# A change to a kernel

A Trainium2 kernel in raw Bass for eight cores. Each change is traced through the code before it is run; then its result is given, and at the end why.

## The inputs

From the reference program:

~~~python
D_MODEL = 1024
BATCH = 8
SEQ = 2048
DEPTH = 1
DEC_BATCH = 16
DEC_SEQ = 16
PAST_LEN = 4096
CHUNK = 64
MIX_WIDTH = D_MODEL
RET_WIDTH = MIX_WIDTH // 2
HG_WIDTH = MIX_WIDTH - RET_WIDTH
RET_HEADS = 4
RET_DK = RET_WIDTH // RET_HEADS
RET_DV = RET_WIDTH // RET_HEADS
HG_HEADS = 4
HG_DK = HG_WIDTH // HG_HEADS
HG_DV = HG_WIDTH // HG_HEADS
IN_WIDTH = 4 * RET_WIDTH + 4 * HG_WIDTH
ROPE_THETA = 10000.0
EPS = 1e-6
kernel_name = "hybrid_retention_hgrn2_stream_step"
def setup_inputs(seed: int = 0) -> dict:
    key = jax.random.key(seed)
    ks = jax.random.split(key, 9)
    x_prompt = jax.random.normal(ks[0], (BATCH, SEQ, D_MODEL), jnp.float32)
    x_sample = jax.random.normal(ks[1], (DEC_BATCH, DEC_SEQ, D_MODEL), jnp.float32)
    state_ret = 0.5 * jax.random.normal(ks[2], (DEPTH, DEC_BATCH, RET_HEADS, RET_DK, RET_DV), jnp.float32)
    state_hgrn = 0.3 * jax.random.normal(ks[3], (DEPTH, DEC_BATCH, HG_HEADS, HG_DK, HG_DV), jnp.float32)
    w_in = jax.random.normal(ks[4], (DEPTH, D_MODEL, IN_WIDTH), jnp.float32) * D_MODEL ** -0.5
    w_out = jax.random.normal(ks[5], (DEPTH, MIX_WIDTH, D_MODEL), jnp.float32) * MIX_WIDTH ** -0.5
    g_pre = 1.0 + 0.05 * jax.random.normal(ks[6], (DEPTH, D_MODEL), jnp.float32)
    g_post = 1.0 + 0.05 * jax.random.normal(ks[7], (DEPTH, D_MODEL), jnp.float32)
    lower_bounds = 0.1 * jax.random.normal(ks[8], (DEPTH + 1, HG_WIDTH), jnp.float32)
    return {"x_prompt": x_prompt, "x_sample": x_sample, "state_ret": state_ret, "state_hgrn": state_hgrn,
            "w_in": w_in, "w_out": w_out, "g_pre": g_pre, "g_post": g_post, "lower_bounds": lower_bounds}
~~~

## The kernel

This version passes the check below. Parts that the changes do not touch are left out, as marked.

~~~python
import sys
import numpy as np
from contextlib import ExitStack
import concourse.bass as bass
import concourse.mybir as mybir
from concourse.bass_utils import run_bass_kernel_spmd
F32 = mybir.dt.float32
BF16 = mybir.dt.bfloat16
ALU = mybir.AluOpType
AF = mybir.ActivationFunctionType
PE, ACT, DVE, POOL, SP = "pe", "act", "dve", "pool", "sp"
ENGS = (PE, ACT, DVE, POOL, SP)
D_MODEL = 1024
SEQ = 2048
DEC_SEQ = 16
PAST_LEN = 4096
EPS = 1e-6
N_CORES = 8
N_BANKS = 8
DMA_RATE = 310.0
DMA_RATE_0 = 230.0
HW_SHARE = 0.45
TR_SHARE = 0.08
class Bank:
    def __init__(self, reserve):
        self.reserve = reserve
        self.idx = 0
class Net:
    def __init__(self):
        self.t = 0.0
        self.queues = ([], [])
        self.coming = []
    def issue(self, t, soft, nbytes, op, tr):
        self.coming.append([max(t, self.t), 0 if soft else 1, float(nbytes), op, tr])
        self.coming.sort(key=lambda x: x[0])
# ... lines 36 to 68 left out
class Sched:
    def __init__(self):
        self.ops = []
        self.last_w = {}
        self.readers = {}
        self.jitter = None
    def op(self, eng, fn, reads=(), writes=(), dma_key=None, deps=()):
        oid = len(self.ops)
        d = set(deps)
        for b in reads:
            w = self.last_w.get(b)
            if w is not None:
                d.add(w)
        for b in writes:
            w = self.last_w.get(b)
            if w is not None:
                d.add(w)
            d.update(self.readers.get(b, ()))
        d.discard(oid)
        self.ops.append(dict(eng=eng, fn=fn, deps=d, dma_key=dma_key, sig=False, sem=None, val=0, line=sys._getframe(1).f_lineno,
                             writes=tuple(writes), banks=[b for b in dict.fromkeys(tuple(reads) + tuple(writes)) if isinstance(b, Bank)]))
        for b in reads:
            self.readers.setdefault(b, []).append(oid)
        for b in writes:
            self.last_w[b] = oid
            self.readers[b] = []
        return oid
    def estimate_costs(self):
        class _Ins:
            def then_inc(self, *a, **k):
                return self
        class _Fake:
            def __init__(self, eng):
                self.eng = eng
                self.cost = 0.0
                self.lat = 0.0
                self.port = False
                self.nbytes = 0
# ... lines 107 to 139 left out
                        nsb = sum(1 for a_ in ins_ if not a_.tensor.name.startswith("bank"))
                        if nsb == 2 or (nsb == 1 and len(ins_) == 1 and name in ("tensor_copy", "tensor_scalar") and
                                        ins_[0].dtype == F32 and not out.tensor.name.startswith("bank")):
# ... lines 143 to 177 left out
    def bank(self, reserve=0):
        v = Bank(reserve)
        return v
    def list_schedule(self):
# ... lines 182 to 204 left out
        for i, o in enumerate(ops):
            prio[i] += o.get("boost", 0.0)
        if self.jitter is not None:
            noise = np.random.RandomState(self.jitter[0]).uniform(-1.0, 1.0, n) * self.jitter[1]
            for i in range(n):
                prio[i] += float(noise[i])
        XLAT = 110.0
        WIN = 300.0
# ... lines 213 to 218 left out
        for i, o in enumerate(ops):
            if ndeps[i] == 0:
                avail[o["eng"]].append(i)
        free_t = {e: 900.0 for e in ENGS}
        cold, port_free = 0.0, 0.0
# ... lines 224 to 226 left out
        def free_bank(v):
            fr = [k for k in range(N_BANKS) if held[k] is None or left[held[k]] == 0]
            if len(fr) <= v.reserve:
                return None
            return min(fr, key=lambda k: (free_at[k], k))
        def landed(until):
            out = net.advance(until)
            for i, t in out:
                o = ops[i]
                t += o["lat"]
                o["t_land"] = t
                for sx in succ[i]:
                    ready_t[sx] = max(ready_t[sx], t + XLAT)
                    ndeps[sx] -= 1
                    if ndeps[sx] == 0:
                        avail[ops[sx]["eng"]].append(sx)
            return len(out)
        while done < n:
# ... lines 245 to 299 left out
            if o["port"]:
                port_free = fin + 40.0
            order[e].append(i)
            done += 1
            dlat = o["lat"]
# ... lines 305 to 313 left out
            for sx in succ[i]:
# ... lines 315 to 318 left out
                if ndeps[sx] == 0:
                    avail[ops[sx]["eng"]].append(sx)
        landed(1e9)
        self.est_makespan = max(max(free_t.values()), max(o.get("t_land", 0.0) for o in ops))
        return order
    def add_fillers(self, order, filler):
# ... lines 325 to 327 left out
        for i, o in enumerate(ops):
            for v in o["banks"]:
                users.setdefault(v, []).append(i)
        held = [None] * N_BANKS
        new = []
        prev_fin = ops[dep_op]["t_fin"] + 400.0
        nfill = [0]
        def put(cnt, deps, k):
            for _ in range(cnt):
                new.append(len(ops))
                ops.append(dict(eng=PE, fn=lambda e: fn(e, k), deps=deps, dma_key=None, sig=False, sem=None, val=0, line=0,
                                writes=(), banks=[], cost=fdur, lat=0.0, nbytes=0))
                nfill[0] += 1
        def done_at(d):
            return ops[d]["t_land"] if ops[d]["dma_key"] is not None else ops[d]["t_fin"]
        def idle_bank(t):
            best = None
            for k in range(N_BANKS):
                u = users[held[k]] if held[k] is not None else []
                f = max([done_at(d) for d in u], default=0.0)
                if f + 300.0 < t and (best is None or f < best[0]):
                    best = (f, k, u)
            return best
        for i in order[PE]:
            o = ops[i]
            gap = o["t_start"] - prev_fin
            if o["t_start"] < t_max:
                if gap > gap_min:
                    bk = idle_bank(prev_fin)
                    if bk is not None:
                        put(int((gap - margin) / fdur), {dep_op} | set(bk[2]), bk[1])
            elif gap > late_min:
                bk = idle_bank(prev_fin)
                if bk is not None:
                    chain = []
                    d = i
                    while True:
# ... lines 365 to 368 left out
                        if done_at(d) < prev_fin:
                            break
                        chain.append(d)
                    put(burst, {dep_op} | set(bk[2]), bk[1])
                    for d in reversed(chain[1:]):
                        put(burst, {dep_op, d} | set(bk[2]), bk[1])
            prev_fin = max(prev_fin, o["t_fin"])
            if o["allocs"] is not None:
                held[o["allocs"].idx] = o["allocs"]
            new.append(i)
        order[PE] = new
        self.n_fillers = nfill[0]
        return order
    def emit(self, nc, stack, reorder=True, filler=None):
# ... lines 383 to 402 left out
        esem = {e: stack.enter_context(nc.semaphore("sem_" + e)) for e in (PE, ACT, DVE, POOL)}
        dsem, dcount = {}, {}
        ecount = {e: 0 for e in ENGS}
        for i, o in enumerate(ops):
            if o["dma_key"] is not None:
                k = o["dma_key"]
                if k not in dsem:
                    dsem[k] = stack.enter_context(nc.semaphore("dsem%d" % len(dsem)))
# ... lines 411 to 440 left out
        def _(e):
            run(e, PE)
        @block.scalar
        def _(e):
            run(e, ACT)
        @block.vector
        def _(e):
            run(e, DVE)
        @block.gpsimd
        def _(e):
            run(e, POOL)
        @block.sync
        def _(e):
            run(e, SP)
def rsl(start, n):
    stop = start - n
    return slice(start, stop if stop >= 0 else None, -1)
def build_nc(limit=None, marks=None):
    nc = bass.Bass("TRN2", target_bir_lowering=False)
    def din(name, shape):
        return nc.dram_tensor(name, list(shape), F32, kind="ExternalInput").ap()
    def dout(name, shape):
        return nc.dram_tensor(name, list(shape), F32, kind="ExternalOutput").ap()
# ... lines 464 to 475 left out
    gl = din("gl", [128, 2, 4])
    yp = dout("yp", [SEQ, D_MODEL])
    ys = dout("ys", [2 * DEC_SEQ, D_MODEL])
    nrp = dout("nrp", [4, 128, 128])
    nhp = dout("nhp", [4, 128, 128])
    nrs = dout("nrs", [2, 4, 128, 128])
    nhs = dout("nhs", [2, 4, 128, 128])
    with ExitStack() as st:
        def sb(name, shape, dt):
            return st.enter_context(nc.sbuf_tensor(name, list(shape), dt))
        LS = 48
        NSLOT = 4
        CW = 129
        Wi = sb("Wi", [128, 8, 4096], BF16)
        Wo = sb("Wo", [128, 8, 1024], BF16)
        gpre = sb("gpre", [128, 1024], F32)
        gpost = sb("gpost", [128, 1024], F32)
        NROT, NQT, NQK = 3, 1, 3
        rot = [sb("rot%d" % i, [128, 192], F32) for i in range(NROT)]
# ... lines 495 to 502 left out
        xs = [sb("xs%d" % i, [128, 1024], F32) for i in range(2)]
        xr = [sb("xr%d" % i, [128, 1024], F32) for i in range(2)]
        xbf = [sb("xbf%d" % i, [128, 1024], BF16) for i in range(2)]
        mhalf = sb("mhalf", [128, 4], F32)
        ssx = sb("ssx", [128, 4], F32)
        rsx = sb("rsx", [128, 4], F32)
        xTs = [sb("xT%d" % i, [128, 8, 512], BF16) for i in range(2)]
        tA = [sb("tA%d" % i, [128, 512], F32) for i in range(2)]
        tB = [sb("tB%d" % i, [128, 512], F32) for i in range(2)]
        NF = 2
# ... lines 513 to 523 left out
        V = [sb("V%d" % i, [128, 1024], BF16) for i in range(NSLOT)]
        gate = [sb("gate%d" % i, [128, 1024], BF16) for i in range(NSLOT)]
        Kth = sb("Kth", [128, 512], BF16)
        AT = sb("AT", [128, 8, 128], BF16)
# ... lines 528 to 532 left out
        ogT = sb("ogT", [128, 8, 128], BF16)
        ss2 = sb("ss2", [128, 2], F32)
        rs2 = sb("rs2", [128, 1], F32)
        psum = [st.enter_context(nc.psum_tensor("bank%d" % i, [128, 512], F32)) for i in range(N_BANKS)]
        def pb(v):
            return psum[v.idx]
        def pbb(v):
            return psum[v.idx][:].bitcast(BF16)
        S = Sched()
        stores = []
        late_dma = []
        warm = sb("warm", [128, 1], F32)
        S.op(DVE, lambda e: e.memset(warm[:], 0.0), writes=["warm"])
        S.op(ACT, lambda e: e.activation(out=warm[:], in_=warm[:], func=AF.Tanh), reads=["warm"], writes=["warm"])
        S.op(POOL, lambda e: e.memset(ident[:], 1.0), writes=["ident"])
# ... lines 548 to 571 left out
        for i in range(NF):
            S.op(POOL, lambda e, i=i: e.memset(fG[i][:, :, CW - 1:CW], 1.0), writes=[("fG", i)])
        gid = S.op(SP, lambda e: e.dma_start(out=gpre[:], in_=g_pre), writes=["gpre"], dma_key="gpre")
        S.ops[gid]["boost"] = 19.5e6
        late_dma.append(S.op(SP, lambda e: e.dma_start(out=gpost[:], in_=g_post), writes=["gpost"], dma_key="gpost"))
        S.op(SP, lambda e: e.dma_start(out=tkT[:], in_=tk), writes=["tk"], dma_key="tk")
        S.op(SP, lambda e: e.dma_start(out=glT[:], in_=gl), writes=["glT"], dma_key="glT")
        S.op(SP, lambda e: e.dma_start(out=lbt[:], in_=lbs.rearrange("p (r h) -> p r h", r=2)), writes=["lbt"], dma_key="lbt")
        LBC = ["lbc0", "lbc1"]
        class Blk:
            pass
        def prompt_block(b):
            k = Blk()
            k.b, k.par, k.L, k.rows, k.nt, k.nch, k.cw, k.cl, k.ti, k.ns = b, b % 2, 128, 128, 512, 4, CW, 128, 0, 4
            k.xT = xTs[k.par]
            k.QT, k.KT = QTh[k.par], KTh[k.par]
            k.sample = False
            return k
        def sample_block():
            k = Blk()
            k.b, k.par, k.L, k.rows, k.nt, k.nch, k.cw, k.cl, k.ti, k.ns = 4, 0, 16, LS, LS, 2, 17, 16, 1, 1
            k.xT = xTs[0]
            k.QT, k.KT = QTh[0], KTh[0]
            k.sample = True
            return k
        nA = [0]
        first_norms = []
        def stage_A(k, j):
            i = nA[0]
            nA[0] += 1
            slot = i % 2
            L = k.rows
            xbuf, xkey = xs[slot], ("xs", slot)
            if i in (2, 3):
                xbuf, xkey = xr[slot], ("xr", slot)
            if k.sample:
                S.op(POOL, lambda e: e.memset(xbuf[0:LS, :], 0.0), writes=[xkey])
                S.op(SP, lambda e: e.dma_start(out=xbuf[0:16, :], in_=xsm[0:16, :]), writes=[xkey], dma_key=("xsm", 0))
                S.op(SP, lambda e: e.dma_start(out=xbuf[32:48, :], in_=xsm[16:32, :]), writes=[xkey], dma_key=("xsm", 1))
            else:
                t0 = (k.b * 4 + j) * 128
                xid = S.op(SP, lambda e: e.dma_start(out=xbuf[:], in_=xp[t0:t0 + 128, :]), writes=[xkey], dma_key=xkey)
                if i < 4:
                    S.ops[xid]["boost"] = 20e6 - 1e6 * i
                elif i < 6:
                    S.ops[xid]["deps"].add(S.last_w[('Wi', 5, 3)])
            n0 = len(S.ops)
            junk, jk = (xbf[slot], [("xbf", slot)]) if i >= 4 else (gate[i], [("gate", i, 0), ("gate", i, 512)])
            sq = i % 4
            S.op(ACT, lambda e: e.activation(out=junk[0:L, :], in_=xbuf[0:L, :], func=AF.Square, scale=1.0 / 32,
# ... lines 622 to 626 left out
            S.op(POOL, lambda e: e.tensor_tensor(out=rsx[0:L, sq:sq + 1], in0=ssx[0:L, sq:sq + 1],
                                                 in1=mhalf[0:L, 0:1], op=ALU.pow),
                 reads=[("ssx", sq), "mhalf"], writes=[("rsx", sq)])
            S.op(DVE, lambda e: e.scalar_tensor_tensor(out=xbf[slot][0:L, :], in0=xbuf[0:L, :], scalar=rsx[0:L, sq:sq + 1],
                                                       in1=gpre[0:L, :], op0=ALU.mult, op1=ALU.mult),
                 reads=[xkey, ("rsx", sq), "gpre"], writes=[("xbf", slot)])
            if i == 3:
                first_norms.append(len(S.ops) - 1)
            if (k.b >= 2 and not k.sample):
                S.op(SP, lambda e: e.dma_start_transpose(out=k.xT[:, :, j * 128:(j + 1) * 128], in_=xbf[slot][:, :]),
                     reads=[("xbf", slot)], writes=[("xT", k.par, j)], dma_key=("xtr", slot))
            else:
                T = S.bank()
                def tr(e):
                    ins = None
                    for kc in range(8):
                        ins = e.transpose(out=pbb(T)[:, kc * L:(kc + 1) * L], in_=xbf[slot][0:L, kc * 128:(kc + 1) * 128],
                                          identity=ident[0:L, 0:L])
                    return ins
                S.op(PE, tr, reads=[("xbf", slot), "ident"], writes=[T, ("xT", k.par, j)])
                S.op(ACT, lambda e: e.activation(out=k.xT[:, :, j * 128:j * 128 + L],
                                                 in_=pbb(T)[:, 0:8 * L].rearrange("p (k l) -> p k l", k=8), func=AF.Copy),
# ... lines 649 to 652 left out
        def WK(seg, q0=0, q1=4, nm="Wi"):
            return [(nm, seg, q) for q in range(q0, q1)]
        def proj_fm(k, col0, seg, claim):
            v = S.bank(reserve=RESP)
            nt = k.nt
            def mm(e):
                ins = None
                for kc in range(8):
                    ins = e.matmul(pb(v)[:, 0:nt], lhsT=Wi[:, kc, col0:col0 + 128], rhs=k.xT[:, kc, 0:nt],
                                   start=(kc == 0), stop=(kc == 7))
                return ins
            S.op(PE, mm, reads=WK(seg) + [("xT", k.par, j) for j in range(k.ns)], writes=[v] + claim)
            return v
        def proj_tm(k, j, seg, claim):
            v = S.bank(reserve=RESP)
            L = k.rows
            parts = 4 if (not k.sample and k.b == 0 and seg < 2) else 1
            for q in range(parts):
                k0, k1 = q * 8 // parts, (q + 1) * 8 // parts
                def mm(e, k0=k0, k1=k1):
                    ins = None
                    for kc in range(k0, k1):
                        ins = e.matmul(pb(v)[0:L, :], lhsT=k.xT[:, kc, j * 128:j * 128 + L], rhs=Wi[:, kc, seg * 512:(seg + 1) * 512],
                                       start=(kc == 0), stop=(kc == 7))
                    return ins
                S.op(PE, mm, reads=WK(seg, k0 // 2, k1 // 2) + [("xT", k.par, j)], writes=[v] + (claim if q == 0 else []))
            return v
        def lb_chain():
            S.op(DVE, lambda e: e.tensor_tensor(out=lbd[:], in0=lbt[:, 0, :], in1=lbt[:, 1, :], op=ALU.subtract),
                 reads=["lbt"], writes=["lbd"], deps=first_norms)
            S.op(ACT, lambda e: e.activation(out=lbd[:], in_=lbd[:], func=AF.Tanh, scale=0.5), reads=["lbd"], writes=["lbd"])
            S.op(DVE, lambda e: e.tensor_scalar(out=lbc[:, 0, :], in0=lbd[:], scalar1=0.25, scalar2=0.75, op0=ALU.mult, op1=ALU.add),
                 reads=["lbd"], writes=["lbc0"])
            S.op(DVE, lambda e: e.tensor_scalar(out=lbc[:, 1, :], in0=lbd[:], scalar1=-0.25, scalar2=0.25, op0=ALU.mult, op1=ALU.add),
                 reads=["lbd"], writes=["lbc1"])
        def set_ret_dec(k):
            for c in range(k.nch):
                S.op(DVE, lambda e, c=c: e.tensor_copy(out=decSs[k.par][:, c, 0:4], in_=glT[:, k.ti, :]),
                     reads=["glT"], writes=[("decS", k.par, c, h) for h in range(4)], deps=first_norms)
        nB = [0]
        def stage_B_hg(k, h):
            f = nB[0] % NF
            nB[0] += 1
            cl, nch, step = k.cl, k.nch, (1 if not k.sample else 2)
            G, R, SQ, IV = fG[f], fR[f], fQ, inv[f]
            def tok(t):
                return t[:, 0:k.nt].rearrange("p (c l) -> p c l", l=cl)[:, ::step, :]
            def pack(t):
                return t[:, 0:nch * cl].rearrange("p (c l) -> p c l", l=cl)
            v = proj_fm(k, 5 * 512 + h * 128, 5, [("fF", f)])
            S.op(ACT, lambda e: e.activation(out=pb(v)[:, 0:k.nt], in_=pb(v)[:, 0:k.nt], func=AF.Tanh, scale=0.5),
                 reads=[v], writes=[v])
            S.op(ACT, lambda e: e.activation(out=pb(v)[:, 0:k.nt], in_=pb(v)[:, 0:k.nt], func=AF.Identity, scale=lbc[:, 1, h:h + 1],
                                             bias=lbc[:, 0, h:h + 1]),
                 reads=[v] + LBC, writes=[v])
            st_ = cl * step
            for c in range(nch):
                S.op(DVE, lambda e, c=c: e.tensor_tensor_scan(out=G[:, c, rsl(cl - 1, cl)], data0=pb(v)[:, rsl(c * st_ + cl - 1, cl)], data1=zer[:, 0:cl],
                                                              initial=1.0, op0=ALU.mult, op1=ALU.add),
                     reads=[v, "zer"], writes=[("fG", f)] if c == 0 else [("fG", f, c)])
            gk = [("fG", f)] + [("fG", f, c) for c in range(1, nch)]
            S.op(DVE, lambda e: e.reciprocal(out=IV[:, 0:nch].unsqueeze(2), in_=G[:, 0:nch, 0:1]),
                 reads=gk, writes=[("inv", f)])
            S.op(ACT, lambda e: e.activation(out=decSs[k.par][:, 0:nch, 4 + h:5 + h], in_=G[:, 0:nch, 0:1], func=AF.Copy),
                 reads=gk, writes=[("decS", k.par, c, 4 + h) for c in range(nch)])
            S.op(POOL, lambda e: e.tensor_tensor(out=(tok(k.KT[:, 0, h, :]) if k.sample else k.KT[:, :, h, :]), in0=G[:, 0:nch, 1:cl + 1],
                                                 in1=G[:, 0:nch, 0:cl], op=ALU.subtract),
                 reads=gk, writes=[("KT", k.par, h)])
            for c in range(nch):
                S.op(DVE, lambda e, c=c: e.tensor_tensor_scan(out=pack(R)[:, c, :], data0=pb(v)[:, c * st_:c * st_ + cl], data1=zer[:, 0:cl],
                                                              initial=IV[:, c:c + 1], op0=ALU.mult, op1=ALU.add),
                     reads=[v, "zer", ("inv", f), ("fF", f)], writes=[("fR", f)] if c == 0 else [("fR", f, c)])
            v2 = proj_fm(k, 4 * 512 + h * 128, 4, ["fQ"])
            S.op(ACT, lambda e: e.activation(out=pack(SQ), in_=tok(pb(v2)), func=AF.Silu),
                 reads=[v2], writes=["fQ"])
            S.op(POOL, lambda e: e.tensor_tensor(out=tok(k.QT[:, h, :]), in0=pack(SQ), in1=pack(R), op=ALU.mult),
                 reads=["fQ", ("fR", f)] + [("fR", f, c) for c in range(1, nch)], writes=[("QT", k.par, h)])
        nT = [0]
        def stage_B_ret(k, j, sl, sq, rs_):
            L = k.rows
            T = S.bank()
            dsts = []
            for which in (0, 1):
                ts = nT[0] % 2
                nT[0] += 1
                v = proj_tm(k, j, which, [("tA", ts), ("tB", ts)] if k.sample or k.b else ["first"])
                cosb = rot[rs_][0:L, 0:64].unsqueeze(1).to_broadcast([L, 8, 64])
                sinb = rot[rs_][0:L, 64:192].rearrange("p (t d) -> p t d", t=2).unsqueeze(1).to_broadcast([L, 4, 2, 64])
                S.op(DVE, lambda e, v=v, ts=ts, cosb=cosb: e.tensor_tensor(out=tA[ts][0:L, :].rearrange("p (a d) -> p a d", d=64),
                                                                           in0=pb(v)[0:L, :].rearrange("p (a d) -> p a d", d=64),
                                                                           in1=cosb, op=ALU.mult),
                     reads=[v, ("rot", rs_)], writes=[("tA", ts)])
                S.op(DVE, lambda e, v=v, ts=ts, sinb=sinb: e.tensor_tensor(out=tB[ts][0:L, :].rearrange("p (h t d) -> p h t d", t=2, d=64),
                                                                           in0=pb(v)[0:L, :].rearrange("p (h t d) -> p h t d", t=2, d=64)[:, :, ::-1, :],
                                                                           in1=sinb, op=ALU.mult),
                     reads=[v, ("rot", rs_)], writes=[("tB", ts)])
# ... lines 749 to 751 left out
                else:
                    dst, dk = Ktr[sl], ("Ktr", sl)
                S.op(POOL, lambda e, ts=ts, dst=dst: e.tensor_tensor(out=dst[0:L, :], in0=tA[ts][0:L, :], in1=tB[ts][0:L, :], op=ALU.add),
                     reads=[("tA", ts), ("tB", ts)], writes=[dk])
                dsts.append((dst, dk))
            if (k.b >= 1 and not k.sample):
                for w_, (dst, dk) in enumerate(dsts):
                    S.op(SP, lambda e, w_=w_, dst=dst: e.dma_start_transpose(out=QKr[sq][:, w_ * 4:w_ * 4 + 4, :], in_=dst[:, :]),
                         reads=[dk], writes=[("QKr", sq, w_)], dma_key=("qtr", sq, w_))
            else:
                def tr(e):
                    ins = None
                    for w_, (dst, dk) in enumerate(dsts):
                        for h in range(4):
                            o = (w_ * 4 + h) * L
                            ins = e.transpose(out=pbb(T)[:, o:o + L], in_=dst[0:L, h * 128:(h + 1) * 128], identity=ident[0:L, 0:L])
                    return ins
# ... lines 769 to 771 left out
        def stage_C(k, j, sl):
            L = k.rows
            for seg, kind, off in ((2, "v", 0), (6, "v", 512), (3, "g", 0), (7, "g", 512)):
                v = proj_tm(k, j, seg, [("V" if kind == "v" else "gate", sl, off)])
                if seg == 2:
                    vd = tkT[0:L, k.ti, 0:4].unsqueeze(2).to_broadcast([L, 4, 128])
                    S.op(DVE, lambda e, v=v, vd=vd: e.tensor_tensor(out=V[sl][0:L, 0:512].rearrange("p (h e) -> p h e", h=4),
                                                                    in0=pb(v)[0:L, :].rearrange("p (h e) -> p h e", h=4),
                                                                    in1=vd, op=ALU.mult),
                         reads=[v, "tk"], writes=[("V", sl, 0)])
                elif kind == "v":
                    S.op(ACT, lambda e, v=v, off=off: e.activation(out=V[sl][0:L, off:off + 512], in_=pb(v)[0:L, :], func=AF.Copy),
                         reads=[v], writes=[("V", sl, off)])
                else:
                    S.op(ACT, lambda e, v=v, off=off: e.activation(out=gate[sl][0:L, off:off + 512], in_=pb(v)[0:L, :], func=AF.Silu),
                         reads=[v], writes=[("gate", sl, off)])
        nD = [0]
        sc0 = [None]
        def stage_D(k, j, sl, sq, states, fresh):
            L = k.rows
# ... lines 792 to 794 left out
            cs = slice(j * 128, j * 128 + L)
            mask = maskS if k.sample else maskT
            for g in range(2):
                hs = range(g * 4, g * 4 + 4)
# ... lines 799 to 809 left out
                for c, (p0, Sst, Sb, kS, kSb) in enumerate(states):
                    if fresh:
                        continue
                    cc = c if k.sample else j
                    S.op(POOL, lambda e, Sst=Sst, cc=cc, g=g, gsl=gsl: e.tensor_tensor(
                        out=Sst[:, gsl].rearrange("p (h e) -> p h e", h=4), in0=Sst[:, gsl].rearrange("p (h e) -> p h e", h=4),
# ... lines 816 to 820 left out
                def sc(e, hs=hs, Kf=Kf, Qf=Qf, vsc=vsc):
                    ins = None
                    for q_, h in enumerate(hs):
                        ins = e.matmul(pb(vsc)[0:L, q_ * L:(q_ + 1) * L], lhsT=Kf(h), rhs=Qf(h), start=True, stop=True)
                    return ins
                scid = S.op(PE, sc, reads=qkk, writes=[vsc, ("AT", g)])
                if g == 0:
# ... lines 828 to 830 left out
                    del late_dma[:]
                S.op(DVE, lambda e, g=g, vsc=vsc: e.tensor_tensor(out=AT[0:L, g * 4:(g + 1) * 4, 0:L],
                                                                  in0=pb(vsc)[0:L, 0:4 * L].rearrange("p (h t) -> p h t", h=4),
                                                                  in1=mask[0:L, 0:L].unsqueeze(1).to_broadcast([L, 4, L]), op=ALU.mult),
                     reads=[vsc, "maskT", "maskS"], writes=[("AT", g)])
                if g == 1:
                    if (k.b >= 1 and not k.sample):
                        S.op(SP, lambda e: e.dma_start_transpose(out=Kth[:, :].rearrange("p (h d) -> p h d", h=4), in_=k.KT[:, j, :, :].rearrange("p h s -> p (h s)")),
                             reads=[("KT", par, h) for h in range(4)], writes=["Kth"], dma_key="ktr")
                    else:
                        T = S.bank()
                        def ktr(e, hs=hs, T=T):
                            ins = None
                            for q_, h in enumerate(hs):
                                ins = e.transpose(out=pbb(T)[0:L, q_ * 128:(q_ + 1) * 128], in_=Kf(h), identity=ident[:])
                            return ins
# ... lines 847 to 850 left out
                def omm(e, hs=hs, vo=vo, Qf=Qf):
                    ins = None
                    for q_, h in enumerate(hs):
                        ins = e.matmul(pb(vo)[0:L, q_ * 128:(q_ + 1) * 128], lhsT=AT[0:L, h, 0:L], rhs=V[sl][0:L, h * 128:(h + 1) * 128],
                                       start=True, stop=fresh)
                        if not fresh:
                            for (p0, Sst, Sb, kS, kSb) in states:
                                cl = k.cl
                                ins = e.matmul(pb(vo)[p0:p0 + cl, q_ * 128:(q_ + 1) * 128], lhsT=Qf(h)[:, p0:p0 + cl],
                                               rhs=Sb[:, h * 128:(h + 1) * 128], start=False, stop=True)
                    return ins
                S.op(PE, omm, reads=[("AT", g), ("V", sl, g * 512)] + [(s[4], g) for s in states] + qkk, writes=[vo] + [("og", vs, h) for h in hs])
                gsl = slice(g * 512, (g + 1) * 512)
                for (p0, Sst, Sb, kS, kSb) in states:
                    vd = S.bank()
                    def dsm(e, hs=hs, vd=vd, p0=p0, Kt=Kt):
                        ins = None
                        p1 = p0 + k.cl
                        for q_, h in enumerate(hs):
                            ins = e.matmul(pb(vd)[:, q_ * 128:(q_ + 1) * 128], lhsT=Kt[p0:p1, q_ * 128:(q_ + 1) * 128],
                                           rhs=V[sl][p0:p1, h * 128:(h + 1) * 128], start=True, stop=True)
                        return ins
                    S.op(PE, dsm, reads=[kkt, ("V", sl, g * 512)], writes=[vd])
                    if not fresh:
                        S.op(DVE, lambda e, vd=vd, Sst=Sst, gsl=gsl: e.tensor_tensor(out=Sst[:, gsl], in0=pb(vd)[:, :], in1=Sst[:, gsl], op=ALU.add),
                             reads=[vd, kS[g], (kSb, g)], writes=[kS[g]])
                    else:
                        S.op(DVE, lambda e, vd=vd, Sst=Sst, gsl=gsl: e.tensor_copy(out=Sst[:, gsl], in_=pb(vd)[:, :]),
                             reads=[vd], writes=[kS[g]])
                for q_, h in enumerate(hs):
                    S.op(ACT, lambda e, q_=q_, h=h, vo=vo: e.activation(out=ogs[vs][0:L, h * 128:(h + 1) * 128], in_=pb(vo)[0:L, q_ * 128:(q_ + 1) * 128],
                                                                        func=AF.Square, scale=128.0 ** -0.5, accum_out=ssq[vs][0:L, h:h + 1]),
                         reads=[vo], writes=[("ssq", vs, h), ("og", vs, h)])
# ... lines 884 to 889 left out
                for q_, h in enumerate(hs):
                    S.op(DVE, lambda e, q_=q_, h=h, vo=vo: e.scalar_tensor_tensor(out=ogs[vs][0:L, h * 128:(h + 1) * 128],
                                                                                 in0=pb(vo)[0:L, q_ * 128:(q_ + 1) * 128],
                                                                                 scalar=rsq[vs][0:L, h:h + 1],
                                                                                 in1=gate[sl][0:L, h * 128:(h + 1) * 128],
                                                                                 op0=ALU.mult, op1=ALU.mult),
                         reads=[vo, ("rsq", vs, g), ("gate", sl, g * 512)], writes=[("og", vs, h)])
            return vs
        def stage_E(k, j, vs):
            L = k.rows
            og = ogs[vs]
            slot = vs
            acc = not k.sample and not (k.b == 3 and j == 3)
            t0 = (k.b * 4 + j) * 128
            if k.sample:
                S.op(POOL, lambda e: e.memset(xr[slot][0:LS, :], 0.0), writes=[("xr", slot)])
                S.op(SP, lambda e: e.dma_start(out=xr[slot][0:16, :], in_=xsm[0:16, :]), writes=[("xr", slot)], dma_key=("xrm", 0), deps=[sc0[0]])
                S.op(SP, lambda e: e.dma_start(out=xr[slot][32:48, :], in_=xsm[16:32, :]), writes=[("xr", slot)], dma_key=("xrm", 1), deps=[sc0[0]])
            elif not acc:
                t0 = (k.b * 4 + j) * 128
                S.op(SP, lambda e: e.dma_start(out=xr[slot][:], in_=xp[t0:t0 + 128, :]), writes=[("xr", slot)], dma_key=("xr", slot),
                     deps=[sc0[0]] + ([S.last_w[("Wi", 7, 3)]] if k.b == 0 else []))
            if (k.b >= 1 and not k.sample and not (k.b == 3 and j == 3)):
                S.op(SP, lambda e: e.dma_start_transpose(out=ogT[:, :, :], in_=og[:, :]), reads=[("og", vs, h) for h in range(8)],
                     writes=["ogT"], dma_key="otr")
            else:
                T = S.bank()
                def tr(e):
                    ins = None
                    for kc in range(8):
                        ins = e.transpose(out=pbb(T)[:, kc * L:(kc + 1) * L], in_=og[0:L, kc * 128:(kc + 1) * 128], identity=ident[0:L, 0:L])
                    return ins
                S.op(PE, tr, reads=[("og", vs, h) for h in range(8)] + ["ident"], writes=[T, "ogT"])
                S.op(ACT, lambda e: e.activation(out=ogT[:, :, 0:L], in_=pbb(T)[:, 0:8 * L].rearrange("p (k l) -> p k l", k=8), func=AF.Copy),
                     reads=[T], writes=["ogT"])
            ybk = []
            for n in range(2):
                y = S.bank(reserve=RESY)
                ybk.append(y)
                def mm(e, n=n, y=y):
                    ins = None
                    for kc in range(8):
                        ins = e.matmul(pb(y)[0:L, :], lhsT=ogT[:, kc, 0:L], rhs=Wo[:, kc, n * 512:(n + 1) * 512],
                                       start=(kc == 0), stop=(kc == 7))
                    return ins
                S.op(PE, mm, reads=["ogT"] + WK(n, nm="Wo"), writes=[y])
                S.op(ACT, lambda e, n=n, y=y: e.activation(out=og[0:L, n * 512:(n + 1) * 512], in_=pb(y)[0:L, :], func=AF.Square, scale=1.0 / 32,
                                                           accum_out=ss2[0:L, n:n + 1]),
                     reads=[y], writes=[("ss2", n)] + [("og", vs, n * 4 + r) for r in range(4)])
                if not acc:
                    S.op(DVE, lambda e, n=n, y=y: e.tensor_tensor(out=pb(y)[0:L, :], in0=pb(y)[0:L, :],
                                                                  in1=gpost[0:L, n * 512:(n + 1) * 512], op=ALU.mult),
                         reads=[y, "gpost", ("ss2", n)], writes=[y])
            S.op(POOL, lambda e: e.tensor_scalar(out=rs2[0:L, :], in0=ss2[0:L, 0:1], scalar1=ss2[0:L, 1:2], scalar2=EPS,
                                                op0=ALU.add, op1=ALU.add), reads=[("ss2", 0), ("ss2", 1)], writes=["rs2"])
            S.op(POOL, lambda e: e.tensor_tensor(out=rs2[0:L, :], in0=rs2[0:L, :], in1=mhalf[0:L, 0:1], op=ALU.pow),
                 reads=["rs2", "mhalf"], writes=["rs2"])
            if acc:
                for n in range(2):
                    S.op(DVE, lambda e, n=n: e.scalar_tensor_tensor(out=xr[slot][0:L, n * 512:(n + 1) * 512], in0=pb(ybk[n])[0:L, :],
                                                                    scalar=rs2[0:L, 0:1], in1=gpost[0:L, n * 512:(n + 1) * 512],
                                                                    op0=ALU.mult, op1=ALU.mult),
                         reads=[ybk[n], "rs2", "gpost"], writes=[("xr", slot) if n == 0 else ("xr1", slot)])
                S.op(POOL, lambda e: e.dma_start(out=xr[slot][:], in_=xp[t0:t0 + 128, :], accum_op=ALU.add),
                     reads=[("xr1", slot)], writes=[("xr", slot)], dma_key=("xacc", slot))
            else:
                for n in range(2):
                    S.op(DVE, lambda e, n=n: e.scalar_tensor_tensor(out=xr[slot][0:L, n * 512:(n + 1) * 512], in0=pb(ybk[n])[0:L, :],
                                                                    scalar=rs2[0:L, 0:1], in1=xr[slot][0:L, n * 512:(n + 1) * 512],
                                                                    op0=ALU.mult, op1=ALU.add),
                         reads=[ybk[n], "rs2", ("xr", slot), ("xr1", slot)], writes=[("xr", slot), ("xr1", slot)])
            if k.sample:
                stores.append(S.op(SP, lambda e: e.dma_start(out=ys[0:16, :], in_=xr[slot][0:16, :]), reads=[("xr", slot), ("xr1", slot)], dma_key=("sts", 0)))
                stores.append(S.op(SP, lambda e: e.dma_start(out=ys[16:32, :], in_=xr[slot][32:48, :]), reads=[("xr", slot), ("xr1", slot)], dma_key=("sts", 1)))
            else:
                stores.append(S.op(SP, lambda e: e.dma_start(out=yp[t0:t0 + 128, :], in_=xr[slot][:]), reads=[("xr", slot), ("xr1", slot)], dma_key=("st", slot)))
        def store_state(dst_r, dst_h, tag, Sbuf, kS):
            for dst, g, nm in ((dst_r, 0, "r"), (dst_h, 1, "h")):
                stores.append(S.op(SP, lambda e, dst=dst, g=g: e.dma_start(out=dst.rearrange("h d e -> d h e"),
                                                                           in_=Sbuf[:, g * 512:(g + 1) * 512].rearrange("p (h e) -> p h e", h=4)),
                                   reads=[kS[g]], dma_key=("sst", tag, nm)))
        RESP, RESY = 3, 1
        blocks = [prompt_block(b) for b in range(4)]
        smp = sample_block()
        ntile = [0]
        def rot_load(rs_, t0):
            rid = S.op(SP, lambda e: e.dma_start(out=rot[rs_][:], in_=rot_p[t0:t0 + 128, :]), writes=[("rot", rs_)], dma_key=("rot", rs_))
            return rid
        def front(k):
            for j in range(k.ns):
                stage_A(k, j)
            if k.b == 0:
                lb_chain()
            if k.sample or k.b < 2:
                set_ret_dec(k)
            if k.sample:
                for i in range(NF):
                    S.op(POOL, lambda e, i=i: e.memset(fG[i][:, 0:2, 16:17], 1.0), writes=[("fG", i)] + [("fG", i, c) for c in range(1, 4)])
                S.op(POOL, lambda e: e.memset(k.QT[:, :, 0:LS], 0.0), writes=[("QT", k.par, h) for h in range(4)])
                S.op(POOL, lambda e: e.memset(k.KT[:, 0, :, 0:LS], 0.0), writes=[("KT", k.par, h) for h in range(4)])
            for h in range(4):
                stage_B_hg(k, h)
        def tile(k, j):
            n = ntile[0]
            ntile[0] += 1
            sl, sq, rs_ = n % NSLOT, n % NQK, n % NROT
            if k.sample:
                S.op(POOL, lambda e: e.memset(rot[rs_][0:LS, :], 0.0), writes=[("rot", rs_)])
                for p0 in (0, 32):
                    S.op(SP, lambda e, p0=p0: e.dma_start(out=rot[rs_][p0:p0 + 16, :], in_=rot_s), writes=[("rot", rs_)], dma_key=("rots", p0))
            else:
                rot_load(rs_, (k.b * 4 + j) * 128)
            stage_B_ret(k, j, sl, sq, rs_)
            stage_C(k, j, sl)
            if k.sample:
                states = []
                for c in range(2):
                    for src, g, nm in ((sret, 0, "r"), (shg, 1, "h")):
                        S.op(SP, lambda e, src=src, g=g, c=c: e.dma_start(out=xs[c][:, g * 512:(g + 1) * 512].rearrange("p (h e) -> p h e", h=4),
                                                                          in_=src[c].rearrange("h d e -> d h e")),
                             reads=[("xs", c)], writes=[("xsS", c, g)], dma_key=("sld", nm, c), deps=S.readers.get(("xs", c), ()))
                    states.append((32 * c, xs[c], xbf[c], (("xsS", c, 0), ("xsS", c, 1)), ("xbf", c)))
            else:
                states = [(0, Sst_p, Sb_p, ("S0", "S1"), "Sb")]
            vs = stage_D(k, j, sl, sq, states, (not k.sample) and k.b == 0 and j == 0)
            if k.sample:
                for c in range(2):
                    store_state(nrs[c], nhs[c], ("s", c), xs[c], states[c][3])
            elif k.b == 3 and j == 3:
                store_state(nrp, nhp, "p", Sst_p, ("S0", "S1"))
            stage_E(k, j, vs)
        for b in range(4):
            front(blocks[b])
            if b == 3:
                for j in range(4):
                    if j == 4:
                        front(smp)
                        tile(smp, 0)
                    tile(blocks[b], j)
                if 4 == 4:
                    front(smp)
                    tile(smp, 0)
            else:
                for j in range(4):
                    tile(blocks[b], j)
        S.op(SP, lambda e: e.nop(), deps=stores)
        def filler_fn(e, k):
            return e.matmul(psum[k][:, 0:128], lhsT=ident[:], rhs=ident[:], start=True, stop=True)
        S.jitter = (3, 500.0)
        S.emit(nc, st, filler=(filler_fn, ident_ready, 700.0, 400.0, 60.0, 16000.0, 1300.0, 6))
    return nc
def _host_tables():
    d = 128
    inv = (1.0 / (np.float32(10000.0) ** (np.arange(0, d, 2, dtype=np.float32) / np.float32(d)))).astype(np.float32)
    def rot(pos):
        ang = (pos.astype(np.float32)[:, None] * inv[None, :]).astype(np.float32)
        c = np.cos(ang).astype(np.float32)
        s = np.sin(ang).astype(np.float32)
        return np.ascontiguousarray(np.concatenate([c, -s, s], axis=1)).astype(np.float32)
    rot_p = rot(np.arange(SEQ, dtype=np.float32))
    rot_s = rot(PAST_LEN + np.arange(DEC_SEQ, dtype=np.float32))
    lg = np.log((1.0 - 2.0 ** (-5.0 - np.arange(4, dtype=np.float32))).astype(np.float32)).astype(np.float64)
    def tok(L):
        t = np.arange(L, dtype=np.float64)
        vdec = np.exp(lg[None, :] * (L - 1.0 - t[:, None])) * (128.0 ** -0.5)
        eps = EPS * np.exp(2.0 * lg[None, :] * (L - 1.0 - t[:, None]))
        return np.concatenate([vdec, eps, np.full((L, 4), EPS)], axis=1)
    tk = np.zeros((128, 2, 12), dtype=np.float64)
    tk[:, 0, :] = tok(128)
    tk[:, 1, 4:] = EPS
    for s0 in (0, 32):
        tk[s0:s0 + 16, 1, :] = tok(16)
    glv = np.stack([np.exp(lg * 128.0), np.exp(lg * 16.0)], axis=0).astype(np.float32)
    gl = np.ascontiguousarray(np.broadcast_to(glv[None], (128, 2, 4))).astype(np.float32)
    return dict(rot_p=rot_p, rot_s=rot_s, tk=tk.astype(np.float32), gl=gl)
_NC_CACHE = {}
def kernel(x_prompt, x_sample, state_ret, state_hgrn, w_in, w_out, g_pre, g_post, lower_bounds):
    f32 = lambda a: np.ascontiguousarray(np.asarray(a, dtype=np.float32))
    x_prompt, x_sample = f32(x_prompt), f32(x_sample)
    state_ret, state_hgrn = f32(state_ret), f32(state_hgrn)
    w_in, w_out, g_pre, g_post, lower_bounds = f32(w_in), f32(w_out), f32(g_pre), f32(g_post), f32(lower_bounds)
    if "nc" not in _NC_CACHE:
        _NC_CACHE["nc"] = build_nc()
        _NC_CACHE["tabs"] = _host_tables()
    nc = _NC_CACHE["nc"]
    tabs = _NC_CACHE["tabs"]
    in_maps = []
    for c in range(N_CORES):
        m = dict(tabs)
        m["xp"] = x_prompt[c]
        m["xsm"] = np.ascontiguousarray(x_sample[2 * c:2 * c + 2].reshape(2 * DEC_SEQ, D_MODEL))
        m["sret"] = np.ascontiguousarray(state_ret[0, 2 * c:2 * c + 2])
        m["shg"] = np.ascontiguousarray(state_hgrn[0, 2 * c:2 * c + 2])
        m["w_in"] = w_in[0]
# ... lines 1084 to 1086 left out
        m["lbs"] = np.ascontiguousarray(lower_bounds.reshape(2, 4, 128).transpose(2, 0, 1)).reshape(128, 8)
        in_maps.append(m)
    res = run_bass_kernel_spmd(nc, in_maps, core_ids=list(range(N_CORES)))
    r = res.results
    y_p = np.stack([r[c]["yp"] for c in range(N_CORES)], axis=0)
    y_s = np.concatenate([r[c]["ys"].reshape(2, DEC_SEQ, D_MODEL) for c in range(N_CORES)], axis=0)
    nrp = np.stack([r[c]["nrp"] for c in range(N_CORES)], axis=0)[None]
    nrs = np.concatenate([r[c]["nrs"] for c in range(N_CORES)], axis=0)[None]
# ... lines 1095 to 1099 left out
~~~

## The check

Each version is built for the chip and then run in the instruction-level simulator with its race detector on. The run must end, and the outputs must be finite and agree with the reference within bounds. A version can fail by a data race, a semaphore race, a deadlock, NaN or inf, wrong values, a read of memory that it has not written, or a refusal by the build. The simulator fills memory that was never written with NaN and refuses most reads of bytes that still belong to an earlier tile.

## Change 1, to the kernel above

~~~diff
--- before.py
+++ after.py
@@ -937,9 +937,10 @@
                                                            accum_out=ss2[0:L, n:n + 1]),
                      reads=[y], writes=[("ss2", n)] + [("og", vs, n * 4 + r) for r in range(4)])
                 if not acc:
-                    S.op(DVE, lambda e, n=n, y=y: e.tensor_tensor(out=pb(y)[0:L, :], in0=pb(y)[0:L, :],
+                    yk, yd = ([("tA", n)], []) if k.sample else ([y], [("ss2", n)])
+                    S.op(DVE, lambda e, n=n, y=y: e.tensor_tensor(out=tA[n][0:L, :] if k.sample else pb(y)[0:L, :], in0=pb(y)[0:L, :],
                                                                   in1=gpost[0:L, n * 512:(n + 1) * 512], op=ALU.mult),
-                         reads=[y, "gpost", ("ss2", n)], writes=[y])
+                         reads=[y, "gpost"] + yd, writes=yk)
             S.op(POOL, lambda e: e.tensor_scalar(out=rs2[0:L, :], in0=ss2[0:L, 0:1], scalar1=ss2[0:L, 1:2], scalar2=EPS,
                                                 op0=ALU.add, op1=ALU.add), reads=[("ss2", 0), ("ss2", 1)], writes=["rs2"])
             S.op(POOL, lambda e: e.tensor_tensor(out=rs2[0:L, :], in0=rs2[0:L, :], in1=mhalf[0:L, 0:1], op=ALU.pow),
@@ -954,13 +955,18 @@
                      reads=[("xr1", slot)], writes=[("xr", slot)], dma_key=("xacc", slot))
             else:
                 for n in range(2):
-                    S.op(DVE, lambda e, n=n: e.scalar_tensor_tensor(out=xr[slot][0:L, n * 512:(n + 1) * 512], in0=pb(ybk[n])[0:L, :],
+                    S.op(DVE, lambda e, n=n: e.scalar_tensor_tensor(out=xr[slot][0:L, n * 512:(n + 1) * 512],
+                                                                    in0=tA[n][0:L, :] if k.sample else pb(ybk[n])[0:L, :],
                                                                     scalar=rs2[0:L, 0:1], in1=xr[slot][0:L, n * 512:(n + 1) * 512],
                                                                     op0=ALU.mult, op1=ALU.add),
-                         reads=[ybk[n], "rs2", ("xr", slot), ("xr1", slot)], writes=[("xr", slot), ("xr1", slot)])
+                         reads=[("tA", n) if k.sample else ybk[n], "rs2", ("xr", slot), ("xr1", slot)], writes=[("xro", slot, n)])
             if k.sample:
-                stores.append(S.op(SP, lambda e: e.dma_start(out=ys[0:16, :], in_=xr[slot][0:16, :]), reads=[("xr", slot), ("xr1", slot)], dma_key=("sts", 0)))
-                stores.append(S.op(SP, lambda e: e.dma_start(out=ys[16:32, :], in_=xr[slot][32:48, :]), reads=[("xr", slot), ("xr1", slot)], dma_key=("sts", 1)))
+                stores.append(S.op(SP, lambda e: e.dma_start(out=ys[0:16, :], in_=xr[slot][0:16, :]), reads=[("xr", slot), ("xro", slot, 0), ("xro", slot, 1)], dma_key=("sts", 0)))
+                stores.append(S.op(SP, lambda e: e.dma_start(out=ys[16:32, :], in_=xr[slot][32:48, :]), reads=[("xr", slot), ("xro", slot, 0), ("xro", slot, 1)], dma_key=("sts", 1)))
+            elif not acc:
+                for n in range(2):
+                    stores.append(S.op(SP, lambda e, n=n: e.dma_start(out=yp[t0:t0 + 128, n * 512:(n + 1) * 512], in_=xr[slot][:, n * 512:(n + 1) * 512]),
+                                       reads=[("xr", slot), ("xro", slot, n)], dma_key=("sth", n)))
             else:
                 stores.append(S.op(SP, lambda e: e.dma_start(out=yp[t0:t0 + 128, :], in_=xr[slot][:]), reads=[("xr", slot), ("xr1", slot)], dma_key=("st", slot)))
         def store_state(dst_r, dst_h, tag, Sbuf, kS):
@@ -1035,7 +1041,7 @@
         S.op(SP, lambda e: e.nop(), deps=stores)
         def filler_fn(e, k):
             return e.matmul(psum[k][:, 0:128], lhsT=ident[:], rhs=ident[:], start=True, stop=True)
-        S.jitter = (3, 500.0)
+        S.jitter = (13, 500.0)
         S.emit(nc, st, filler=(filler_fn, ident_ready, 700.0, 400.0, 60.0, 16000.0, 1300.0, 6))
     return nc
 def _host_tables():
~~~

### Trace

1. The hunks.
- Hunk 1 (stage_E, `not acc`): for the sample tile the `gpost` multiply writes SBUF `tA[n][0:L, :]` instead of the PSUM bank `pb(y)`. Its keys become `reads=[y, "gpost"]`, `writes=[("tA", n)]`. The read of `("ss2", n)` and the write of `y` go. The prompt tile b=3, j=3 keeps `[y]` and `("ss2", n)`.
- Hunk 2a: the final `scalar_tensor_tensor` takes `in0=tA[n]` for the sample. Its writes change from `("xr", slot), ("xr1", slot)` to the new key `("xro", slot, n)`.
- Hunk 2b: the sample stores read `("xr", slot)` and both `xro` keys. The tile b=3, j=3 gets two half stores to `yp`, with new DMA keys `("sth", 0)` and `("sth", 1)`, hence two new semaphores.
- Hunk 3: jitter seed 3 becomes 13, which alters priorities, engine order and bank choice.

2. Which tiles reach the changed code. `acc = not k.sample and not (k.b == 3 and j == 3)`. Tiles n=0 to 14 have `acc` true and run the unchanged branch. Tile n=15 (b=3, j=3, L=128) and tile n=16 (sample, L=48) have `acc` false. The sample is traced last: `front(smp)`, `tile(smp, 0)` follow the j loop.

3. The dependency rule in `Sched.op`. A read adds `last_w` of the key. A write adds `last_w` and all `readers`. Two ops that only read a key get no edge: `self.readers.setdefault(b, []).append(oid)` records them for a later writer alone. The lines of `emit`, `list_schedule` and `run` that turn edges into waits are left out.

4. Hunk 1, sample tile, half n=0. Three ops touch bank `y`:
- PE `mm`, `writes=[y]`, eight matmuls into `pb(y)[0:48, :]`.
- ACT Square, `in_=pb(y)[0:L, :]`, `reads=[y]`, `writes=[("ss2", n)] + og keys`.
- DVE multiply, `in0=pb(y)[0:L, :]`.
Before the change the DVE op depended on the ACT op twice: by reading `("ss2", n)`, whose last writer is the Square, and by writing `y`, whose readers include the Square. After the change `yd = []` and `yk = [("tA", n)]`. The DVE op's dependencies are the writer of `y` (the PE `mm`), the writer of `gpost` (an early DMA), and the last writer and readers of `("tA", n)`.

5. Does the `tA` chain order the multiply after the Square? The last writer of `("tA", ts)` is the DVE cos multiply in the sample's `stage_B_ret`, and its reader is the POOL add into `dst`. Both lie upstream of the sample's stage_D and so upstream of `mm`. Neither follows the Square. In the other direction, the Square writes `ss2` and `og` keys, whose earlier users do not include the multiply. No edge joins the two ops.

6. What both engines then do. Each waits for the same PE `mm` and reads partitions 0 to 47, all 512 fp32 columns, of the same bank: quadrant 0 and half of quadrant 1. The Trainium skill, page "PSUM — Partial Sum Buffer", states that any two different engines on one bank and quadrant collide, a ScalarE read with a VectorE read included, and that the hardware does not arbitrate. The two reads are unordered in the same bank and quadrants. The same holds for n=1 on its own bank.

7. Could the schedule order them by accident? The DVE queue is in order, so a DVE op placed ahead of the multiply that waited on an ACT count at or above the Square's would close the gap. Candidates at the end of the kernel: the sample's stage_D DVE ops all precede `ogT` and `mm`. The final `scalar_tensor_tensor` ops read `rs2`, which needs both Squares through POOL, but each also reads `("tA", n)`. The one for n=0 follows multiply 0 by data, so multiply 0 cannot be covered by it. The one for n=1 follows multiply 1. An order of multiply 0, final 0, multiply 1 would cover n=1 only. Leftover ops of tile 15 could wait on ACT, but they would have to wait on an ACT op queued after the sample's Square 0. The sample's states are separate from `Sst_p`, so some interleaving is possible, while shared `AT`, `ogT`, `ss2` and `rs2` keys put most of tile 15 first: the sample's Square writes `("ss2", n)` after tile 15's POOL read of it. Cover for n=0 is unlikely on any seed.

8. Is the unordered pair already in use elsewhere? In stage_D the DVE read of `vo` lists `("rsq", vs, g)` and `("og", vs, h)`, which follow the Squares. The state copies and `AT` reads use one engine per bank. In `stage_B_hg` the ACT ops write `v`, and the scans follow. In the `acc` branch the DVE read lists `rs2`. Every printed ACT and DVE pair on a bank has an edge; the new pair is the exception.

9. Operand legality. The multiply has one PSUM input and one SBUF input and writes fp32 `tA[n]` of shape [48, 512]. The final op for the sample has `tA[n]`, `xr[slot]` and scalar `rs2` all in SBUF from partition 0, so the start partitions match. `tA[n][0:48]` is fully written by the multiply before its read under key `("tA", n)`.

10. Hunk 2a, dropped writes of `xr` and `xr1`. The op still reads `("xr", slot)`, so it follows the loads of x into `xr`. Was the earlier store from this slot finished? The load writes `("xr", slot)` and so waits for all its readers, the store among them. The two halves n=0 and n=1 touch disjoint columns 0:512 and 512:1024 and need no mutual order. Tile 15 and the sample take their slot from `vs`, set in left-out lines. If they share a slot, the sample's memset writes `("xr", slot)` and waits for tile 15's final ops and half stores, all of which read that key.

11. Hunk 2b. Each half store reads `("xro", slot, n)`, written by the op that fills those 512 columns. Shapes are [128, 512] on both sides, rows 1920 to 2047 of `yp`. Each has its own key and semaphore, used once, and both join `stores` for the closing `nop`. The sample stores list both `xro` keys, so rows 0:16 and 32:48 are complete.

12. Values. The sample result is `(y * gpost) * rs2 + x`, as before, and the Square still reads unscaled `y`, which is no longer overwritten.

13. Hunk 3. A new seed reorders within recorded edges. Bank release counts users through `banks`, and the multiply still lists `y` among its reads, so the bank is held until both readers finish.

14. Weighing. Arithmetic, stores and `xr` ordering close. The open fault is the sample tile's ACT Square and DVE multiply reading the same PSUM bank and quadrants with no edge. The residual doubt is whether left-out lines of `emit` add a wait, or whether two reads are let through. The forecast is a PSUM bank conflict reported as a data race at the sample tile's n=0 bank.

Verdict before the run: it fails with a data race (chance of passing: 36 in 100).

### Result

The version failed with a data race.

~~~text
PsumBankConflict: PSUM bank conflict (core 0): Activation READ(bank1) and the earlier DVE READ(bank1) both use PSUM bank 1, partitions 0-31, and nothing orders them: the earlier instruction is DVE instruction #520 and engine Activation is only synchronized with DVE instructions through #516.
Prior Instruction I-4470 : DVE TensorTensor out=[dt.float32@tA0_set:[[512, 48], [1, 512]]] in=[dt.float32@bank1_set:[[512, 48], [1, 512]], dt.float32@gpost_set:[[1024, 48], [1, 512]]] op=AluOpType.mult  update:S[sem_dve]++1
Current Instruction I-3527 : ACT Activation out=[dt.bfloat16@og0_set:[[1024, 48], [1, 512]], dt.float32@ss2_set:[[2, 48], [1, 1]]] in=[dt.float32@bank1_set:[[512, 48], [1, 512]], 0, 0.03125, 0] func=ActivationFunctionType.Square  update:S[sem_act]++1
~~~

## Trying a fix

Steps 4 to 6 found this. The earlier DVE TensorTensor I-4470 (#520) is the sample multiply into tA0; the current Activation I-3527 is its Square, ordered only through DVE #516. The empty `yd` removed the edge, for both halves. Restoring the `("ss2", n)` read supplies it and keeps `tA[n]`.

~~~diff
--- before.py
+++ after.py
@@ -938,5 +938,5 @@
                      reads=[y], writes=[("ss2", n)] + [("og", vs, n * 4 + r) for r in range(4)])
                 if not acc:
-                    yk, yd = ([("tA", n)], []) if k.sample else ([y], [("ss2", n)])
+                    yk, yd = ([("tA", n)] if k.sample else [y]), [("ss2", n)]
                     S.op(DVE, lambda e, n=n, y=y: e.tensor_tensor(out=tA[n][0:L, :] if k.sample else pb(y)[0:L, :], in0=pb(y)[0:L, :],
                                                                   in1=gpost[0:L, n * 512:(n + 1) * 512], op=ALU.mult),
~~~

Each Square writes `("ss2", n)`, so the multiply of that half now waits for it and the two bank reads are ordered. The edge points forward in trace order and cannot close a dependency cycle. The `tA`, `xro` and half-store keys recount as complete. The added edge shifts the schedule under seed 13, so bank choice or filler placement could expose another conflict, which weighs little because the original kernel had the same edge. Chance of passing: 90 in 100.

The patched version passed the check.

The run confirms that the restored read orders each sample multiply after its Square and that the whole version passes; it was not run on a chip. The patch cures the fault. It gives up the overlap of those two reads and keeps `tA[n]`, `xro` and the half stores, none tested alone. "The empty `yd` removed the edge" is half the story: the dropped write of `y` had carried one too.

## Why change 1 failed

The deciding rule is the one of the Trainium skill, page "PSUM — Partial Sum Buffer", and the simulator enforces it: two engines may not access one bank and quadrant at once, reads against reads included. Before the change two keys protected the pair, the read of `("ss2", n)` and the write of `y`, and either one alone was enough.

On a chip the page reports status 1004 and mostly wrong data for colliding readers where the two reads overlap in time (not run on a chip).

The trace in hindsight. Steps 4 to 6 decided it. One sentence of step 7 is too wide: the sample's stage_D DVE ops do not all precede `ogT` and `mm` by an edge. The adds that write `kS[g]` from `pb(vd)` feed only the state stores, so the schedule may place them later; their printed keys give no wait on the Square, so the forecast stands.

The failing run settles both doubts of step 14: the left-out lines of `emit` add no wait here, and two reads are not let through. Step 7 tested only a DVE wait on ACT, while the message tests ACT's wait on DVE, which falls short of the multiply. Step 10 rested on left-out lines for `vs`, and step 13 on left-out bank release lines; the patched version's pass shows no fault in either under seed 13. The conflict for n=1 was never reported by a run, and the patch gives that half the same edge.

To carry over. When an in-place PSUM op is redirected to SBUF and its write key or an apparently needless read key is dropped, list every engine that still accesses that bank and check that an edge or a chain of edges orders each pair of accesses by different engines that share a quadrant, since a scheduler that orders only against writers leaves two readers free to collide.
